# Re-paced key and value pages and decode softmax, with the first attention blocks of the sample output projection moved on the tensor engine

A Trainium2 kernel in raw Bass, reviewed for correctness before it was run.

## The reference

~~~python
import jax, jax.numpy as jnp
from jax import lax
import numpy as np
D_MODEL = 2048
BATCH = 1
SEQ = 512
DEPTH = 1
DEC_BATCH = 8
DEC_SEQ = 1
PAST_LEN = 4096
PAGE_SIZE = 128
MIX_WIDTH = D_MODEL
POOL_WIDTH = D_MODEL // 4
POOL_WINDOWS = (2, 4, 8, 16)
POOL_GROUPS = len(POOL_WINDOWS)
POOL_GROUP_DIM = POOL_WIDTH // POOL_GROUPS
POOL_STATE = max(POOL_WINDOWS) - 1
CONV_WIDTH = D_MODEL // 4
CONV_K = 3
ATT_WIDTH = MIX_WIDTH - POOL_WIDTH - CONV_WIDTH
HEAD_DIM = 128
N_HEADS = ATT_WIDTH // HEAD_DIM
D_FF = ((8 * D_MODEL // 3 + 255) // 256) * 256
FFN_K = 3
QBLOCK = 128
EPS = 1e-6
D_IN = POOL_WIDTH + 3 * CONV_WIDTH + 3 * ATT_WIDTH + N_HEADS
kernel_name = "hybrid_pool_conv_fox_step"
def rms_norm(x, g):
    x32 = x.astype(jnp.float32)
    y = x32 * lax.rsqrt(jnp.mean(x32 * x32, axis=-1, keepdims=True) + EPS)
    return (y * g.astype(jnp.float32)).astype(x.dtype)
def causal_dwconv(z, prev, w):
    t = z.shape[1]
    zz = jnp.concatenate([prev.astype(z.dtype), z], axis=1)
    out = w[0] * zz[:, 0:t]
    for j in range(1, w.shape[0]):
        out = out + w[j] * zz[:, j:j + t]
    return out, zz[:, zz.shape[1] - (w.shape[0] - 1):]
def causal_pool_mix(u, prev, pool_w, pool_scale):
    b, t, _ = u.shape
    p = prev.shape[1]
    zz = jnp.concatenate([prev.astype(u.dtype), u], axis=1)
    cs = jnp.pad(jnp.cumsum(zz.astype(jnp.float32), axis=1), ((0, 0), (1, 0), (0, 0)))
    hi = p + jnp.arange(t) + 1
    means = []
    for g, win in enumerate(POOL_WINDOWS):
        lo = jnp.maximum(hi - win, 0)
        sl = slice(g * POOL_GROUP_DIM, (g + 1) * POOL_GROUP_DIM)
        cnt = (hi - lo).astype(jnp.float32)[None, :, None]
        means.append((cs[:, hi, sl] - cs[:, lo, sl]) / cnt)
    pooled = (jnp.concatenate(means, axis=-1) - u.astype(jnp.float32)).astype(u.dtype)
    y = jnp.einsum('btgc,gcd->btgd', pooled.reshape(b, t, POOL_GROUPS, POOL_GROUP_DIM), pool_w)
    y = y.reshape(b, t, POOL_WIDTH) * pool_scale
    return y, zz[:, zz.shape[1] - POOL_STATE:]
def fox_attend(q, k, v, c_q, c_k, q_pos, k_pos):
    s = jnp.einsum('bqhd,bkhd->bhqk', q, k, preferred_element_type=jnp.float32) * (HEAD_DIM ** -0.5)
    s = s + jnp.transpose(c_q, (0, 2, 1))[:, :, :, None] - jnp.transpose(c_k, (0, 2, 1))[:, :, None, :]
    mask = k_pos[None, :] <= q_pos[:, None]
    s = jnp.where(mask[None, None], s, -jnp.inf)
    p = jax.nn.softmax(s, axis=-1)
    return jnp.einsum('bhqk,bkhd->bqhd', p.astype(v.dtype), v)
def fox_prompt(q, k, v, logf):
    b, s, h, d = q.shape
    c = jnp.cumsum(logf.astype(jnp.float32), axis=1)
    nb = s // QBLOCK
    qb = q.reshape(b, nb, QBLOCK, h, d).transpose(1, 0, 2, 3, 4)
    cb = c.reshape(b, nb, QBLOCK, h).transpose(1, 0, 2, 3)
    starts = jnp.arange(nb) * QBLOCK
    k_pos = jnp.arange(s)
    def block(args):
        qi, ci, st = args
        return fox_attend(qi, k, v, ci, c, st + jnp.arange(QBLOCK), k_pos)
    o = lax.map(block, (qb, cb, starts))
    return o.transpose(1, 0, 2, 3, 4).reshape(b, s, h * d)
def fox_sample(q, k_new, v_new, logf_new, k_past, v_past, logf_past):
    b, t, h, d = q.shape
    p = k_past.shape[1]
    k = jnp.concatenate([k_past.astype(k_new.dtype), k_new], axis=1)
    v = jnp.concatenate([v_past.astype(v_new.dtype), v_new], axis=1)
    logf = jnp.concatenate([logf_past.astype(jnp.float32), logf_new.astype(jnp.float32)], axis=1)
    c = jnp.cumsum(logf, axis=1)
    o = fox_attend(q, k, v, c[:, p:], c, p + jnp.arange(t), jnp.arange(p + t))
    return o.reshape(b, t, h * d)
def hybrid_layer(x, prev_pool, prev_conv, prev_ffn, attn_fn, norm1_g, w_in, b_f, pool_w, pool_scale, conv_w,
                 q_norm_g, k_norm_g, out_norm_g, w_o, norm2_g, w_up, ffn_conv_w, ffn_conv_b, w_down):
    b, t, _ = x.shape
    xn = rms_norm(x, norm1_g)
    proj = xn @ w_in
    o1 = POOL_WIDTH
    o2 = o1 + CONV_WIDTH
    o3 = o2 + CONV_WIDTH
    o4 = o3 + CONV_WIDTH
    o5 = o4 + ATT_WIDTH
    o6 = o5 + ATT_WIDTH
    o7 = o6 + ATT_WIDTH
    u_pool, h_b, h_c, h_x, q, k, v, f_logit = jnp.split(proj, [o1, o2, o3, o4, o5, o6, o7], axis=-1)
    y_pool, pool_state = causal_pool_mix(u_pool, prev_pool, pool_w, pool_scale)
    conv_out, conv_state = causal_dwconv(h_c * h_x, prev_conv, conv_w)
    y_conv = h_b * conv_out
    q = rms_norm(q.reshape(b, t, N_HEADS, HEAD_DIM), q_norm_g)
    k = rms_norm(k.reshape(b, t, N_HEADS, HEAD_DIM), k_norm_g)
    v = v.reshape(b, t, N_HEADS, HEAD_DIM)
    logf = jax.nn.log_sigmoid(f_logit.astype(jnp.float32) + b_f.astype(jnp.float32))
    y_att = attn_fn(q, k, v, logf)
    g_pool, g_conv, g_att = jnp.split(out_norm_g, [POOL_WIDTH, POOL_WIDTH + CONV_WIDTH])
    mix = jnp.concatenate([rms_norm(y_pool, g_pool), rms_norm(y_conv, g_conv), rms_norm(y_att, g_att)], axis=-1)
    x = x + mix @ w_o
    xn2 = rms_norm(x, norm2_g)
    a, gate = jnp.split(xn2 @ w_up, 2, axis=-1)
    a_conv, ffn_state = causal_dwconv(a, prev_ffn, ffn_conv_w)
    x = x + (jax.nn.silu(a_conv + ffn_conv_b) * gate) @ w_down
    return x, pool_state, conv_state, ffn_state, k, v, logf
def setup_inputs(seed: int = 0) -> dict:
    key = jax.random.key(seed)
    ks = jax.random.split(key, 32)
    f32 = jnp.float32
    n_pages = PAST_LEN // PAGE_SIZE
    n_used = DEC_BATCH * n_pages
    n_pool = n_used + max(1, n_used // 4)
    nrm = lambda k, shape: jax.random.normal(k, shape, f32)
    perm = jax.random.permutation(ks[0], n_pool)[:n_used]
    page_table = perm.reshape(DEC_BATCH, n_pages).astype(jnp.int32)
    return {
        "x_prompt": nrm(ks[1], (BATCH, SEQ, D_MODEL)),
        "x_sample": nrm(ks[2], (DEC_BATCH, DEC_SEQ, D_MODEL)),
        "cache_k": nrm(ks[3], (DEPTH, n_pool, PAGE_SIZE, N_HEADS, HEAD_DIM)),
        "cache_v": nrm(ks[4], (DEPTH, n_pool, PAGE_SIZE, N_HEADS, HEAD_DIM)),
        "cache_logf": jax.nn.log_sigmoid(2.5 + nrm(ks[5], (DEPTH, n_pool, PAGE_SIZE, N_HEADS))),
        "state_pool": nrm(ks[6], (DEPTH, DEC_BATCH, POOL_STATE, POOL_WIDTH)),
        "state_conv": nrm(ks[7], (DEPTH, DEC_BATCH, CONV_K - 1, CONV_WIDTH)),
        "state_ffn": nrm(ks[8], (DEPTH, DEC_BATCH, FFN_K - 1, D_FF)),
        "page_table": page_table,
        "norm1_g": 1.0 + 0.05 * nrm(ks[9], (DEPTH, D_MODEL)),
        "w_in": nrm(ks[10], (DEPTH, D_MODEL, D_IN)) * D_MODEL ** -0.5,
        "b_f": jax.random.uniform(ks[11], (DEPTH, N_HEADS), f32, 1.0, 4.0),
        "pool_w": nrm(ks[12], (DEPTH, POOL_GROUPS, POOL_GROUP_DIM, POOL_GROUP_DIM)) * POOL_GROUP_DIM ** -0.5,
        "pool_scale": 1.0 + 0.05 * nrm(ks[13], (DEPTH, POOL_WIDTH)),
        "conv_w": nrm(ks[14], (DEPTH, CONV_K, CONV_WIDTH)) * CONV_K ** -0.5,
        "q_norm_g": 1.0 + 0.05 * nrm(ks[15], (DEPTH, HEAD_DIM)),
        "k_norm_g": 1.0 + 0.05 * nrm(ks[16], (DEPTH, HEAD_DIM)),
        "out_norm_g": 1.0 + 0.05 * nrm(ks[17], (DEPTH, MIX_WIDTH)),
        "w_o": nrm(ks[18], (DEPTH, MIX_WIDTH, D_MODEL)) * MIX_WIDTH ** -0.5,
        "norm2_g": 1.0 + 0.05 * nrm(ks[19], (DEPTH, D_MODEL)),
        "w_up": nrm(ks[20], (DEPTH, D_MODEL, 2 * D_FF)) * D_MODEL ** -0.5,
        "ffn_conv_w": nrm(ks[21], (DEPTH, FFN_K, D_FF)) * FFN_K ** -0.5,
        "ffn_conv_b": 0.02 * nrm(ks[22], (DEPTH, D_FF)),
        "w_down": nrm(ks[23], (DEPTH, D_FF, D_MODEL)) * D_FF ** -0.5,
    }
def reference(x_prompt, x_sample, cache_k, cache_v, cache_logf, state_pool, state_conv, state_ffn, page_table,
              norm1_g, w_in, b_f, pool_w, pool_scale, conv_w, q_norm_g, k_norm_g, out_norm_g, w_o, norm2_g,
              w_up, ffn_conv_w, ffn_conv_b, w_down):
    b, _, _ = x_prompt.shape
    db = x_sample.shape[0]
    past = page_table.shape[1] * PAGE_SIZE
    dt = x_prompt.dtype
    yp, ys = x_prompt, x_sample
    kp_l, vp_l, fp_l, pp_l, cp_l, ffp_l = [], [], [], [], [], []
    ks_l, vs_l, fs_l, ps_l, cs_l, ffs_l = [], [], [], [], [], []
    for l in range(DEPTH):
        w = (norm1_g[l], w_in[l], b_f[l], pool_w[l], pool_scale[l], conv_w[l], q_norm_g[l], k_norm_g[l],
             out_norm_g[l], w_o[l], norm2_g[l], w_up[l], ffn_conv_w[l], ffn_conv_b[l], w_down[l])
        yp, ps, cs, ffs, kk, vv, ff = hybrid_layer(
            yp, jnp.zeros((b, 0, POOL_WIDTH), dt), jnp.zeros((b, CONV_K - 1, CONV_WIDTH), dt),
            jnp.zeros((b, FFN_K - 1, D_FF), dt), fox_prompt, *w)
        kp_l.append(kk); vp_l.append(vv); fp_l.append(ff); pp_l.append(ps); cp_l.append(cs); ffp_l.append(ffs)
        k_past = cache_k[l, page_table].reshape(db, past, N_HEADS, HEAD_DIM)
        v_past = cache_v[l, page_table].reshape(db, past, N_HEADS, HEAD_DIM)
        f_past = cache_logf[l, page_table].reshape(db, past, N_HEADS)
        attn_s = lambda q, k, v, f, kp=k_past, vp=v_past, fpst=f_past: fox_sample(q, k, v, f, kp, vp, fpst)
        ys, ps, cs, ffs, kk, vv, ff = hybrid_layer(ys, state_pool[l], state_conv[l], state_ffn[l], attn_s, *w)
        ks_l.append(kk); vs_l.append(vv); fs_l.append(ff); ps_l.append(ps); cs_l.append(cs); ffs_l.append(ffs)
    return (yp, ys,
            jnp.stack(kp_l), jnp.stack(vp_l), jnp.stack(fp_l), jnp.stack(pp_l), jnp.stack(cp_l), jnp.stack(ffp_l),
            jnp.stack(ks_l), jnp.stack(vs_l), jnp.stack(fs_l), jnp.stack(ps_l), jnp.stack(cs_l), jnp.stack(ffs_l))
_drawn_inputs = setup_inputs
def setup_inputs(seed=0):
    import zlib
    import numpy as np
    out = dict(_drawn_inputs(seed))
    spreads = {}
    factors = {'pool_scale': 2.98, 'ffn_conv_b': 7.335}
    for name, (base, spread) in spreads.items():
        noise = np.random.default_rng([zlib.crc32(name.encode()), seed]).standard_normal(out[name].shape)
        drawn = base * np.exp(spread * noise) if base else spread * noise
        out[name] = __import__('jax').numpy.asarray(drawn.astype(out[name].dtype))
    for name, factor in factors.items():
        out[name] = (out[name] * factor).astype(out[name].dtype)
    return out
~~~

## The kernel before

This version passed the check below.

Parts that the change does not touch are left out, as marked.

~~~python
import concourse.bass as bass
import numpy as np
from concourse import mybir
from contextlib import ExitStack
F32 = mybir.dt.float32
F32R = mybir.dt.float32r
I32 = mybir.dt.int32
ALU = mybir.AluOpType
ACT = mybir.ActivationFunctionType
AX = mybir.AxisListType
P = 128
D_MODEL = 2048
SEQ = 512
DEC = 8
T = SEQ + DEC
HALF = T // 2
HEADS = 8
HD = 128
PAST = 4096
PAGES = PAST // P
POOL_G = 4
POOL_STATE = 15
CONV_T = 4
D_FF = 5632
KT = D_MODEL // P
FT = D_FF // P
FG = 4
GROUPS = FT // FG
EPS = 1e-6
SCALE = HD ** -0.5
MASKED = -1e30
T_U, T_B, T_C, T_X, T_Q, T_K, T_V, T_F = 0, 4, 8, 12, 16, 24, 32, 40
G1, G2, GO, PS, CW, QG, KG, FW, FB = 0, 16, 32, 48, 52, 64, 65, 66, 198
PARAM_ROWS = 66
RAW = 4096
CHUNK = 1024
RING = 4
CHUNKS = 80
MIX0 = CHUNKS + 1
HEAD0 = MIX0 + 12
HSTEP = 7
TAIL = HEAD0 + HEADS * HSTEP
KEY0 = 2
K_RATE = 2
def page_slots():
    keys, values, k_end, v_end = {}, {}, [], []
    for n in range(DEC * PAGES):
        keys.setdefault(KEY0 + n // K_RATE, []).append(n)
    for r in range(DEC):
        k_end.append(KEY0 + (PAGES * (r + 1) - 1) // K_RATE)
    at = 0
    for r in range(DEC):
        at = max(at, k_end[r] + 4)
        done = 0
        while done < PAGES:
            rate = ((2 if at % 2 == 0 else 0) if at < CHUNKS else (2 if at % 3 else 0) if at < k_end[-1] else
                    (4 if at % 2 == 0 else 2))
            take = min(rate, PAGES - done)
            if take:
                values[at] = [r * PAGES + done + i for i in range(take)]
            done += take
            at += 1
        v_end.append(at - 1)
    return keys, values, k_end, v_end
KEYS, VALUES, K_END, V_END = page_slots()
EARLY = TAIL - HSTEP
OUT0 = TAIL + 1
OUT_CHUNKS = 32
SLOTS = OUT0 + OUT_CHUNKS
LAST = V_END[-1]
assert LAST + 4 < SLOTS
def value_places():
    slot_of = {n: s for s, pages in VALUES.items() for n in pages}
    places, held, loads = [], {}, [0] * RING + [DEC * PAGES // RING] * RING
    for n in range(DEC * PAGES):
        b = n % (2 * RING if K_END[-1] < slot_of[n] < TAIL else RING)
        loads[b] += 1
        places.append((b, loads[b], held.get(b, -1)))
        held[b] = n
    return places, max(held.get(b, -1) for b in range(RING, 2 * RING)), loads
V_PLACES, V_WIDE, V_LOADS = value_places()
K_LAST = {s: r for r, s in enumerate(K_END)}
V_LAST = {s: r for r, s in enumerate(V_END)}
MISC = sorted({s + d for s in K_END for d in (1, 2, 4)} | {s + 1 for s in V_END})
MISC_N = {s: n + 1 for n, s in enumerate(MISC)}
def tile_at(t):
    return T_Q + t if t < 8 else t - 8 + ((t - 8) // 16) * 8
class Count:
    def __init__(self, sem):
        self.sem, self.base, self.n = sem, 0, 0
    def inc(self, ins):
        ins.then_inc(self.sem, 1)
        self.n += 1
        return ins
    def value(self):
        return self.base + self.n
    def loop(self, i, start, per):
        self.base, self.n = i * per + start, 0
    def after(self, value):
        self.base, self.n = value, 0
def hybrid_layer_kernel(nc, a, o):
    ctx = ExitStack()
    with ctx:
        def sb(name, shape, dt=F32):
            return ctx.enter_context(nc.sbuf_tensor("t_" + name, shape, dt))
        def sem(name):
            return ctx.enter_context(nc.semaphore(name))
        with nc.sbuf_tensor("t_aux0", [P, KT * T], F32) as aux0:
            pass
        xh = sb("xh", [P, KT, T], F32R)
        with nc.sbuf_tensor("t_aux1", [P, KT * T], F32) as aux1:
# ... lines 112 to 114 left out
        xT = r1[:, :].rearrange("p (k t) -> p k t", k=KT)
        kring = r1[:, 0:RING * 1024].rearrange("p (s n) -> p s n", s=RING)
        vring = r1[:, KT * T - RING * 1024:KT * T].rearrange("p (s n) -> p s n", s=RING)
        with nc.sbuf_tensor("t_auxW", [P, 2 * RAW], F32) as auxW:
            pass
        wraw = sb("wraw", [P, 2, RAW])
        with nc.sbuf_tensor("t_auxH", [P, 4 * CHUNK], F32) as auxH:
            pass
        wh = sb("wh", [P, 4, CHUNK], F32R)
        with nc.sbuf_tensor("t_auxL", [P, 4 * CHUNK], F32) as auxL:
# ... lines 125 to 138 left out
        S = sb("S", [P, PAGES, HEADS])
# ... lines 140 to 146 left out
        sqx = stg[:, 1, 0:KT * DEC]
        maxall = sb("maxall", [P, DEC, HEADS])
        denall = sb("denall", [P, DEC, HEADS])
        ocomb = sb("ocomb", [P, DEC, HEADS])
# ... lines 151 to 163 left out
        with nc.sbuf_tensor("t_work", [P, 8192], F32) as work:
# ... lines 165 to 180 left out
        sel = work[0:DEC, 7688:7944]
        rsx, rsq = maxall[:, 0, :], denall[0:DEC, 0, :]
        osb = work[:, 7168:7680]
        t3a, t3b, t3c = [work[:, 7680 + 64 * i:7744 + 64 * i] for i in range(3)]
        sqS, gS = work[:, 7872:8000], work[:, 8000:8128]
        rsS = work[:, 8128:8152].rearrange("p (g b) -> p g b", g=3)
        ps = ctx.enter_context(nc.psum_tensor("ps", [P, 8, 512], F32))
        def two(ap):
            return ap.rearrange("p (c t) -> p c t", c=2)
        scr = nc.dram_tensor("scr_proj", (40, P, SEQ), F32, kind="Internal").ap()
        scrx = nc.dram_tensor("scr_x", (KT, P, T), F32, kind="Internal").ap()
        scrc = nc.dram_tensor("scr_c", (HEADS, SEQ), F32, kind="Internal").ap()
        scrq = nc.dram_tensor("scr_q", (DEC, HEADS * HD), F32, kind="Internal").ap()
# ... lines 194 to 260 left out
        N_POOL = k_pages.shape[0]
        R_Q, R_IN, R_O, R_F = 0, 4, 20, 28
        T_IN, T_O, T_FF = 8, 40, 56
        N_CONST = 26
        (Q_SQ, Q_TOT, Q_RED, Q_LOG, Q_RS, Q_X, Q_E0, Q_E1, Q_E2, Q_E3, Q_OUT, Q_ROWS, Q_HSQ, Q_SUM, Q_HLOG,
         Q_HRS, Q_DONE, QO_SQ, QO_TOT, QO_RS, QO_N) = range(1, 22)
        PRIME = RING
# ... lines 268 to 330 left out
        OUT_BLOCKS = SEQ // P + 1
# ... lines 332 to 342 left out
        def _(pool):
# ... lines 344 to 396 left out
            def value_loads(pages):
                pages = [n for n in pages if V_PLACES[n][0] < RING]
                numbers = [pool.value_load(ptr[0:1, n:n + 1], min_val=0, max_val=N_POOL - 1) for n in pages]
                for n, g in zip(pages, numbers):
                    b, _, held = V_PLACES[n]
                    pool.wait_ge(v_used, held + 1 + PRIME)
                    pool.dma_start(vring[:, b, :],
                                   v_pages[bass.ds(g, 1), :, :].rearrange("a p n -> (a p) n")).then_inc(v_loaded[b], 16)
            for s in range(SLOTS):
                value_loads(VALUES.get(s, []))
                if s == MIX0 + 12:
                    sample_stores()
            for i in range(RING):
                pool.wait_ge(v_used, DEC * PAGES + i + 1)
                pool.dma_start(vring[:, i, :], w_o_v[:, 10 + i // 2, 1024 * (i % 2):1024 * (i % 2 + 1)])\
                    .then_inc(v_loaded[i], 16)
            pool.wait_ge(z_act, 3)
            for b in range(DEC):
# ... lines 415 to 423 left out
        def _(sp):
# ... lines 425 to 429 left out
            def rows(lo, n, ap):
                at, row = (0, lo) if lo < P else (lo // P, lo % P)
                sp.dma_start(pv[row:row + n, at * P:(at + 1) * P], ap).then_inc(prow_loaded, 16)
            rows(G1, 16, a["norm1_g"][0].rearrange("(k p) -> k p", p=P))
            rows(G2, 16, a["norm2_g"][0].rearrange("(k p) -> k p", p=P))
# ... lines 435 to 453 left out
            def load_raw(n, slot, source, col, k=KT, width=2 * P):
                if n >= 2:
                    sp.wait_ge(w_lo, n * 4 - 4)
                if R_O + 2 <= n <= R_F + 1:
                    sp.wait_ge(ws_full, n - R_O - 1)
                sp.dma_start(wraw[:, slot, :].rearrange("p (k n) -> p k n", k=k),
                             source[:, :, bass.ds(col, width)]).then_inc(w_loaded[slot], 16)
            for n in range(2):
                load_raw(n, n, w_in_v, (T_Q + 4 + 2 * n) * P)
# ... lines 463 to 467 left out
            def page(ring, pages, loads, used, g, r, p):
                sp.wait_ge(used, r * PAGES + (p + 1))
                sp.dma_start(ring[:, p % RING, :],
                             pages[bass.ds(g, 1), :, :].rearrange("a p n -> (a p) n")).then_inc(loads[p % RING], 16)
            sp.wait_ge(small_loaded, 64)
            load_raw(2, 0, w_in_v, (T_Q + 4) * P)
# ... lines 474 to 489 left out
            for s in range(KEY0, SLOTS):
# ... lines 491 to 519 left out
                for n, g in zip(vp, vg):
# ... lines 521 to 525 left out
                    sp.dma_start(kring[:, b - RING, :],
                                 v_pages[bass.ds(g, 1), :, :].rearrange("a p n -> (a p) n")).then_inc(k_loaded[b - RING], 16)
                n, late = divmod(s - OUT0 + 6, 4)
                if late == 0 and 2 <= n < 8:
# ... lines 530 to 535 left out
            sp.wait_ge(ws_full, 8)
            sp.dma_start(wraw[:, 1, :].rearrange("p (k n) -> p k n", k=2), out_rows(8)).then_inc(w_loaded[1], 16)
            sp.wait_ge(v_used, DEC * PAGES + PRIME)
            sp.dma_start(strows, a["state_ffn"].rearrange("l b j (t n) -> t (l b j) n", n=P)).then_inc(g_states, 16)
            sp.wait_ge(w_lo, 4 * R_F + 4)
            sp.dma_start(wraw[:, 0, :].rearrange("p (k n) -> p k n", k=2), out_rows(12)).then_inc(w_loaded[0], 16)
            sp.wait_ge(y_norm, Y_O1)
            sp.dma_start(wraw[:, 1, :].rearrange("p (k n) -> p k n", k=2), out_rows(14)).then_inc(w_loaded[1], 16)
            sp.wait_ge(x2_ready, KT + 1)
            sp.dma_start(xT[:, 8:14, 0:SEQ], work[:, 4096:7168].rearrange("p (k t) -> p k t", k=6)).then_inc(x2_moved, 16)
# ... lines 546 to 548 left out
            def down(i, n, slot, m):
                sp.wait_ge(w_lo, n * 4 - 4)
                rows_ = w_down_v[:, bass.ds(i * FG, FG), 1024 * m:1024 * (m + 1)]
                sp.dma_start(wraw[:, slot, :].rearrange("p (k n) -> p k n", k=FG), rows_).then_inc(w_loaded[slot], 16)
            def ffn_body(i, more):
                n = i * 6 + R_F
# ... lines 555 to 577 left out
        TOTALS = (5, 5, 2)
        mix_groups = [(0, 4, 512), (4, 8, 512), (8, 16, 1024)]
        @block.tensor
        def _(pe):
# ... lines 582 to 615 left out
            def sample_q(n):
                pe.wait_ge(w_loaded[n % 2], 16 * (n // 2 + 1))
                if n == 0:
                    pe.wait_ge(q_step, Q_X)
                for k in range(KT):
                    lane = 32 * (k % 4)
                    last = mm(ps[lane:lane + DEC, 7 - n // 2, 256 * (n % 2):256 * (n % 2 + 1)], xsn[:, k, :],
                              wraw[:, n % 2, 256 * k:256 * (k + 1)], k < 4, k >= KT - 4)
                last.then_inc(q_step, 1)
            sample_q(0)
# ... lines 626 to 629 left out
            def f_part(k):
# ... lines 631 to 637 left out
                if k == 6:
# ... lines 639 to 641 left out
                    last.then_inc(q_step, 1)
            def products(s, u, kt):
                k = kt % 8
                block_h = wh[:, s, k * P:(k + 1) * P]
                block_l = wl[:, s, k * P:(k + 1) * P]
                for w, x in ((block_h, xh), (block_h, xl), (block_l, xh)):
                    for b in range(2):
                        last = mm(ps[:, 2 * u + b, 0:HALF], w, x[:, kt, b * HALF:(b + 1) * HALF],
                                  kt == 0 and w is block_h and x is xh, kt == KT - 1 and w is block_l)
                return last
            def first_tiles(g, t, normed, us, before=None):
                for u in us:
                    pe.wait_ge(acc_free[u], t)
                for kt in range(KT):
                    half = kt // 8
                    if before is not None:
                        before(kt)
                    pe.wait_ge(n_lo, normed + kt + 1)
                    if kt % 8 == 0:
                        pe.wait_ge(w_lo, g + 2 * us[-1] + half + 1)
                    for u in us:
                        last = products(2 * u + half, u, kt)
                        if u == 0 and kt == 7:
                            last.then_inc(w_used, 1)
                last.then_inc(w_used, 2 * len(us) - 1)
# ... lines 667 to 699 left out
            def value_page(r, p):
                b, load, _ = V_PLACES[r * PAGES + p]
                pe.wait_ge((v_loaded + k_loaded)[b], 16 * load)
                buf = vring[:, b, :] if b < RING else kring[:, b - RING, :]
                for c in range(2):
                    lane = 32 * (2 * (p % 2) + c)
                    last = mm(ps[lane:lane + HEADS, 4, :], Eb[:, r * PAGES + p, :], buf[:, c * 512:(c + 1) * 512],
                              p < 2, p >= PAGES - 2)
                last.then_inc(v_used, 1)
            def value_pages(pages):
                for n in pages:
                    r, p = divmod(n, PAGES)
                    if p == 0:
                        pe.wait_ge(c_p, r + 1)
                        if r:
                            pe.wait_ge(o_rows, r)
                        else:
                            pe.wait_ge(o_zero, 1)
                    value_page(r, p)
            def misc(s):
                if s not in MISC_N:
                    return
                if MISC_N[s] > 1:
                    pe.wait_ge(m_read, MISC_N[s] - 1)
                if s - 1 in K_LAST:
                    pe.wait_ge(c_mx, K_LAST[s - 1] + 1)
                    last = tr(ps[0:HEADS, 7, 0:P], mx8[:, :], P)
                if s - 2 in K_LAST:
                    pe.wait_ge(c_dg, K_LAST[s - 2] + 1)
                    last = mm(ps[:, 7, P:P + HEADS], ones[0:HEADS, :], diag[:, :])
                if s - 4 in K_LAST:
                    pe.wait_ge(c_ps, K_LAST[s - 4] + 1)
                    last = mm(ps[:, 7, 136:144], ones[:, :], ps8[:, :])
                if s - 1 in V_LAST:
                    pe.wait_ge(o_rows, V_LAST[s - 1] + 1)
                    for h in range(HEADS):
                        last = mm(ps[:, 7, 144 + h:145 + h], osb[:, (h % 4) * P:(h % 4 + 1) * P], quad[:, h:h + 1])
                last.then_inc(m_written, 1)
            def states():
                for b in range(2):
                    pe.wait_ge(acc_free[b], CHUNKS // 4 + 1)
                pe.wait_ge(p_states, 48)
                for g in range(POOL_G):
                    tr(ps[:, 0, g * 120:(g + 1) * 120], strow[:, g * P:(g + 1) * P], 120)
                    last = tr(ps[:, 1, g * 16:(g + 1) * 16], cstrow[:, g * P:(g + 1) * P], 16)
                last.then_inc(p_tr, 1)
                pe.wait_ge(s_sq, 1)
                mm(ps[:, 6, 0:64], ones[:, :], sm[:, :, :].rearrange("p h b -> p (h b)")).then_inc(s_sum, 1)
            def sample_rows(n):
                src = ((lambda h: kSn[:, h, :]), (lambda h: projS[:, T_V + h, :]))[n]
                if n == 0:
                    pe.wait_ge(s_pd, 1)
                    mm(ps[:, 6, 64:128], ones[:, :], t3p).then_inc(s_sc, 1)
# ... lines 753 to 792 left out
            def head(h, stage):
# ... lines 794 to 826 left out
                if stage == 6:
# ... lines 828 to 831 left out
                    last.then_inc(h_O, 1)
            def out_chunk(c, at, pages):
                t, half = divmod(c, 2)
                u = t % 2
# ... lines 836 to 840 left out
                for k in range(8):
                    kt = 8 * half + k
                    if c < 2:
                        pe.wait_ge(x_lo, kt + 1)
                    block_h = wh[:, c % 4, k * P:(k + 1) * P]
                    block_l = wl[:, c % 4, k * P:(k + 1) * P]
                    for w, x in ((block_h, xh), (block_h, xl), (block_l, xh)):
                        last = mm(ps[:, 2 * u, :], w, x[:, kt, 0:SEQ], kt == 0 and w is block_h and x is xh,
                                  kt == KT - 1 and w is block_l)
                    if k == 7:
                        last.then_inc(w_used, 1)
                    if k == at:
                        value_pages(pages)
            def sample_out(n):
                pe.wait_ge(w_loaded[n % 2], 16 * ((R_O + n) // 2 + 2))
                if n:
                    pe.wait_ge(ws_kept, n)
                else:
                    pe.wait_ge(y_norm, Y_N)
                for k in range(8):
                    lane = 32 * (k % 4)
                    last = mm(ps[lane:lane + DEC, 5, 0:256], gS[:, k * DEC:(k + 1) * DEC],
                              wraw[:, n % 2, 256 * k:256 * (k + 1)], k < 4, k >= 4)
                last.then_inc(ws_full, 1)
            def sample_out_columns(n):
                pe.wait_ge(ws_kept, n + 1)
                for j in range(2):
                    at = (2 * n + j) * DEC
                    last = mm(ps[:, 6, at:at + DEC], wtmp[:, j * P:(j + 1) * P], lane8[:, :])
                last.then_inc(ws_tr, 1)
            def sample_out_attention(k0, rows):
                for k in (k0, k0 + 1):
                    for c in range(4):
# ... lines 874 to 886 left out
            for s in range(2, SLOTS):
# ... lines 888 to 912 left out
                if s in (CHUNKS + 2, CHUNKS + 3):
                    sample_rows(s - CHUNKS - 2)
                if s in (MIX0 + 5, MIX0 + 11):
                    state_rows((s - MIX0 - 5) // 6)
                if pool_slot(s - 1) is not None:
                    pool_mix(pool_slot(s - 1))
                at_head = head_slot(s)
                if len(late) == 4:
                    value_pages(late[:2])
                    late = late[2:]
                if at_head and at_head[1] != 5:
                    head(*at_head)
                if s in (EARLY, EARLY + 2):
                    mix_totals(((s - EARLY) // 2,))
                if s == EARLY + 4:
                    pe.wait_ge(x_log, 2)
                    pe.wait_ge(y_norm, Y_SQ)
                    mm(ps[:, 5, 0:64], ones[:, :], sqS[:, 0:64]).then_inc(y_norm, 1)
                if s == TAIL:
                    pe.wait_ge(h_rowsC, 2 * HEADS)
                    mix_totals((2,))
                if s == LAST + 2:
                    pe.wait_ge(y_norm, YA_SQ)
                    mm(ps[:, 3, 64:128], ones[:, :], sqS[:, 64:128]).then_inc(y_norm, 1)
                value_pages(late)
                if at_head and at_head[1] == 5:
                    head(*at_head)
                misc(s)
            norm(1)
            def first_ffn_tiles(g):
                def between(u, kt):
                    if (u, kt) == (0, 1):
                        pe.wait_ge(y_norm, YA_N)
                        pe.wait_ge(ws_kept, 8)
                        pe.wait_ge(w_loaded[1], 16 * (R_O // 2 + 6))
                        sample_out_attention(8, lambda k, c: wraw[:, 1, 2048 * k + 512 * c:2048 * k + 512 * (c + 1)])
                        for i in range(RING):
                            pe.wait_ge(v_loaded[i], 16 * (V_LOADS[i] + 1))
                        sample_out_attention(10, lambda k, c: vring[:, 2 * k + c // 2, 512 * (c % 2):512 * (c % 2 + 1)])\
                            .then_inc(y_norm, 1)
                    if (u, kt) == (0, 5):
                        pe.wait_ge(w_loaded[0], 16 * (R_F // 2 + 3))
                        sample_out_attention(12, lambda k, c: wraw[:, 0, 2048 * k + 512 * c:2048 * k + 512 * (c + 1)])\
                            .then_inc(y_norm, 1)
                    if (u, kt) == (0, 10):
                        pe.wait_ge(w_loaded[1], 16 * (R_O // 2 + 7))
                        sample_out_attention(14, lambda k, c: wraw[:, 1, 2048 * k + 512 * c:2048 * k + 512 * (c + 1)])\
                            .then_inc(y_norm, 1)
                    if (u, kt) == (0, 13):
                        pe.wait_ge(y_norm, Y_OUT)
                        for t in range(KT):
                            last = mm(ps[:, 7, 256 + t * DEC:256 + (t + 1) * DEC], osb[:, (t % 4) * P:(t % 4 + 1) * P],
                                      ident[:, 32 * (t // 4):32 * (t // 4) + DEC])
                        last.then_inc(y_norm, 1)
                    if (u, kt) == (1, 0):
                        pe.wait_ge(y_norm, Y2_SQ)
                        mm(ps[:, 3, 0:P], ones[:, :], sqS).then_inc(y_norm, 1)
                        pe.wait_ge(g_states, 16)
                        for s in range(2 * DEC):
                            last = tr(ps[:, 6 + s // 11, (s % 11) * FT:(s % 11 + 1) * FT], strows[:, s, :], FT)
                        last.then_inc(g_tr, 1)
                for b in range(2):
                    if b:
                        pe.wait_ge(y_norm, Y2_LO)
                    for u in range(2):
                        if b == 0:
                            pe.wait_ge(acc_free[u], T_FF // 2 + 1)
                            pe.wait_ge(w_lo, g + 2 * u + 2)
                        for kt in range(KT):
                            if b == 0:
                                between(u, kt)
                                if u == 0:
                                    pe.wait_ge(n_lo, KT + kt + 1)
                            c, k = divmod(kt, 8)
                            block_h = wh[:, 2 * u + c, k * P:(k + 1) * P]
                            block_l = wl[:, 2 * u + c, k * P:(k + 1) * P]
                            for w, x in ((block_h, xh), (block_h, xl), (block_l, xh)):
                                last = mm(ps[:, 2 * u + b, 0:HALF], w, x[:, kt, b * HALF:(b + 1) * HALF],
                                          kt == 0 and w is block_h and x is xh, kt == KT - 1 and w is block_l)
                            if b and k == 7:
                                last.then_inc(w_used, 1)
# ... lines 994 to 997 left out
            def down(i, c0, t0, after=None):
                g = i * 24 + 4 * R_F
                for c in range(8):
# ... lines 1001 to 1003 left out
                    for m in range(2):
                        pe.wait_ge(acc_free[m], i * 12 + (t0 + c + 1))
                        for k in range(FG):
                            at = k * 256 + m * P
                            block_h = wh[:, c % 4, at:at + P]
                            block_l = wl[:, c % 4, at:at + P]
                            for w, x in ((block_h, hh), (block_h, hl), (block_l, hh)):
                                for b in range(2):
                                    last = mm(ps[:, 2 * m + b, 0:HALF], w, x[:, k, b * HALF:(b + 1) * HALF],
                                              k == 0 and w is block_h and x is hh, k == FG - 1 and w is block_l)
                        last.then_inc(g_half if m == 0 else w_used, 1)
                    if after is not None:
                        after(c)
            def out_quarter(q):
# ... lines 1018 to 1035 left out
            last.then_inc(z_ffn, 1)
            down(GROUPS - 1, 16, T_FF // 2 + 4, lambda c: out_quarter(c // 2 - 1) if c in (2, 4, 6) else None)
            for m in range(2):
                pe.wait_ge(acc_free[m], (GROUPS - 1) * 12 + (T_FF // 2 + 13))
            out_quarter(3)
        @block.scalar
        def _(act):
# ... lines 1043 to 1104 left out
            def head(g, c, down=False):
                if c % 4 == 0:
                    n = g // 4 + c // 4
                    late = 0 if n <= R_F else (n % 2) + 1
                    act.wait_ge(w_loaded[n % 2], 16 * (n // 2 + 2 + late))
                act.wait_ge(w_used, g + (c + 1))
                copy(blocks(wh, c, down), raw_chunk(c, down)).then_inc(w_hi, 1)
# ... lines 1112 to 1250 left out
            for s in range(SLOTS):
# ... lines 1252 to 1275 left out
                if s in (CHUNKS + 2, CHUNKS + 3):
                    rows_out(s - CHUNKS - 2)
                if s in (MIX0 + 5, MIX0 + 11):
                    rows_out((s - MIX0 - 5) // 3 + 2)
                    rows_out((s - MIX0 - 5) // 3 + 3)
                g = pool_slot(s - 1)
                if g is not None:
                    pool_out(g)
                g = conv_slot(s - 1)
                if g is not None:
                    act.wait_ge(p_y, 2 * g + 1)
                    mix_square(2 * g, g)
# ... lines 1288 to 1302 left out
                if s == EARLY + 6:
# ... lines 1304 to 1306 left out
                    act.activation(rsS[:, 0:2, :], rsS[:, 0:2, :], ACT.Exp, scale=-0.5).then_inc(y_norm, 1)
                if s == TAIL:
                    act.wait_ge(h_done, HEADS)
                    act.wait_ge(x_lo, 8)
# ... lines 1311 to 1314 left out
                    for n in range(2):
                        act.wait_ge(h_stored[n][1], 16 * 4)
                if s == TAIL + 1:
                    for t in range(8, 12):
                        mix_head(t)
# ... lines 1320 to 1323 left out
                if s >= OUT0:
# ... lines 1325 to 1328 left out
                    if c % 4 == 2:
                        n = c // 4
                        act.wait_ge(ws_full, n + 1)
                        if n:
                            act.wait_ge(ws_tr, n)
                        copy(wtmp, ps[:, 5, 0:256]).then_inc(ws_kept, 1)
                if s == LAST + 2:
                    act.wait_ge(s_e, 1)
                    act.activation(t3b, t3b, ACT.Exp).then_inc(s_x, 1)
                    act.activation(t3c, t3c, ACT.Exp).then_inc(s_x, 1)
                if s == LAST + 3:
                    act.wait_ge(y_norm, YA_RED)
                    act.activation(rsS[:, 2, :], rsS[:, 2, :], ACT.Ln, bias=epsc[:, :], scale=1.0 / 1024).then_inc(y_norm, 1)
                    act.wait_ge(y_norm, YA_LOG)
                    act.activation(rsS[:, 2, :], rsS[:, 2, :], ACT.Exp, scale=-0.5).then_inc(y_norm, 1)
                if s in V_LAST:
                    r = V_LAST[s]
                    act.wait_ge(v_used, (r + 1) * PAGES + PRIME)
                    if r:
                        act.wait_ge(m_written, MISC_N[V_END[r - 1] + 1])
                    copy(osb, ps[:, 4, :]).then_inc(o_rows, 1)
                if s - 3 in K_LAST:
                    r = K_LAST[s - 3]
                    act.wait_ge(c_sub, r + 1)
                    probs = Eb[:, r * PAGES:(r + 1) * PAGES, :]
                    act.activation(probs, probs, ACT.Exp).then_inc(c_p, 1)
            out_square(KT - 1)
            rstds((1,))
            heads(1)
            act.wait_ge(y_norm, Y2_RED)
            act.activation(rsS[:, 0, :], rsS[:, 0, :], ACT.Ln, bias=epsc[:, :], scale=1.0 / D_MODEL).then_inc(y_norm, 1)
            act.wait_ge(y_norm, Y2_LOG)
            act.activation(rsS[:, 0, :], rsS[:, 0, :], ACT.Exp, scale=-0.5).then_inc(y_norm, 1)
            act.wait_ge(y_norm, Y2_N)
            copy(xh[:, :, SEQ:T], gS.rearrange("p (k b) -> p k b", k=KT)).then_inc(y_norm, 1)
            act.wait_ge(g_tr, 1)
            act.wait_ge(x2_moved, 32)
            copy(stfT[:, 0:11, :], ps[:, 6, 0:484].rearrange("p (s f) -> p s f", f=FT)).then_inc(g_stT, 1)
            copy(stfT[:, 11:16, :], ps[:, 7, 0:220].rearrange("p (s f) -> p s f", f=FT)).then_inc(g_stT, 1)
            def ffn(i, us, first_down):
                g = i * 24 + 4 * R_F
                for u in us:
                    for c in (2 * u, 2 * u + 1):
                        head(g, 4 + c, down=first_down is not None and 4 + c >= first_down)
                    act.wait_ge(w_used, g + (4 + 2 * u + 2))
                    pair, gate, n = u // 4, (u // 2) % 2, u % 2
                    if not gate:
                        act.wait_ge(g_cv, i * 4 + (2 * pair + n + 1))
                        act.activation(abuf[:, n, 2:2 + T].rearrange("p (c t) -> p c t", c=2),
# ... lines 1378 to 1385 left out
                if first_down == 20:
                    for c in range(8):
                        head(g, 24 + c, down=c < 4)
                elif first_down is not None:
                    act.wait_ge(z_ffn, 1)
                    for n, (lo, hi) in enumerate(((0, 4), (4, 8), (8, 10))):
# ... lines 1392 to 1403 left out
        def _(dve):
# ... lines 1405 to 1438 left out
            def norm(group, between=None):
# ... lines 1440 to 1447 left out
                for t in range(lo, hi):
# ... lines 1449 to 1456 left out
                    if t > lo:
                        rest(t - 1)
                    if between is not None:
                        between(t)
                rest(hi - 1)
            def raw_chunk(c, down):
                raw, q = wraw[:, (c // 4) % 2, :], c % 4
                if down:
                    return raw.rearrange("p (k n) -> p k n", k=FG)[:, :, q * 256:(q + 1) * 256]
# ... lines 1466 to 1539 left out
            def key_page(r, p):
                dve.wait_ge(k_loaded[p % RING], r * (16 * PAGES // RING) + 16 * (p // RING + 1))
                dve.wait_ge(k_used, r * PAGES + (p + PRIME))
                if p == 0:
                    dve.wait_ge(q_loaded[r % 2], 16 * (r // 2 + 1))
                for h in range(HEADS):
                    last = dve.tensor_tensor_reduce(
                        out=junk[:, h * HD:(h + 1) * HD], in0=kring[:, p % RING, h * HD:(h + 1) * HD],
                        in1=qcur[r % 2][:, h * HD:(h + 1) * HD], scale=SCALE, scalar=0.0, op0=ALU.mult, op1=ALU.add,
                        accum_out=S[:, p, h:h + 1])
                last.then_inc(k_used, 1)
            def softmax(s):
                if s - 1 in K_LAST:
                    r = K_LAST[s - 1]
                    dve.wait_ge(k_used, r * PAGES + (PAGES + PRIME))
                    scored = Eb[:, r * PAGES:(r + 1) * PAGES, :]
                    tt(scored, S[:, :, :], scored, ALU.add).then_inc(c_se, 1)
                    dve.wait_ge(c_se, r + 1)
                    dve.tensor_reduce(mx8[:, :], scored.rearrange("p g h -> p h g"), AX.X, ALU.max).then_inc(c_mx, 1)
                last = None
                if s - 1 in MISC_N:
                    dve.wait_ge(m_written, MISC_N[s - 1])
                if s - 2 in K_LAST:
                    last = dve.tensor_reduce(mx1[:, :], ps[0:HEADS, 7, 0:P], AX.X, ALU.max)
                if s - 3 in K_LAST:
                    r = K_LAST[s - 3]
                    last = dve.tensor_copy(maxall[:, r:r + 1, :], ps[:, 7:8, P:P + HEADS])
                if s - 5 in K_LAST:
                    r = K_LAST[s - 5]
                    last = dve.tensor_copy(denall[:, r:r + 1, :], ps[:, 7:8, 136:144])
                if s - 2 in V_LAST:
                    r = V_LAST[s - 2]
                    last = dve.tensor_copy(ocomb[:, r:r + 1, :], ps[:, 7:8, 144:152])
                if last is not None:
                    last.then_inc(m_read, 1)
                    dve.wait_ge(m_read, MISC_N[s - 1])
                if s - 2 in K_LAST:
                    dve.tensor_scalar(diag[:, :], ident[0:HEADS, 0:HEADS], mx1[:, :], None, ALU.mult).then_inc(c_dg, 1)
                if s - 3 in K_LAST:
                    r = K_LAST[s - 3]
                    scored = Eb[:, r * PAGES:(r + 1) * PAGES, :]
                    tt(scored, scored, maxall[:, r:r + 1, :].broadcast_to([P, PAGES, HEADS]),
                       ALU.subtract).then_inc(c_sub, 1)
                if s - 4 in K_LAST:
                    r = K_LAST[s - 4]
                    dve.wait_ge(c_p, r + 1)
                    dve.tensor_reduce(ps8[:, :], Eb[:, r * PAGES:(r + 1) * PAGES, :].rearrange("p g h -> p h g"), AX.X, ALU.add).then_inc(c_ps, 1)
            t3 = [t.rearrange("p (h b) -> p h b", h=HEADS) for t in (t3p, t3o, t3a, t3b, t3c)]
            def sample_keys(j):
                kv = projS[:, T_K:T_K + HEADS, :]
                if j == 0:
                    dve.wait_ge(tile_kept, 40)
                    tt(sm[:, :, :], kv, kv, ALU.mult).then_inc(s_sq, 1)
                if j == 1:
                    dve.wait_ge(s_rs, 1)
                    dve.scalar_tensor_tensor(kSn[:, :, :], kv, par[:, KG:KG + 1], sm[:, :, :], ALU.mult, ALU.mult)\
                       .then_inc(s_kn, 1)
                    dve.wait_ge(s_kn, 1)
                    tt(t3[0], qS[:, :, :], kSn[:, :, :], ALU.mult).then_inc(s_pd, 1)
                if j == 2:
                    dve.wait_ge(s_sc, 1)
                    dve.tensor_scalar(t3[1], ps[:, 6, 64:128].rearrange("p (h b) -> p h b", h=HEADS), SCALE, None,
                                      ALU.mult).then_inc(s_pd, 1)
            def pool_part(g):
                if g == 0:
                    dve.wait_ge(w_used, 4 + CHUNKS)
# ... lines 1606 to 1655 left out
            def prompt_head(h, stage):
# ... lines 1657 to 1671 left out
                if stage == 4:
                    dve.wait_ge(h_S, h + 1)
                    for i in range(4):
                        last = dve.tensor_reduce(nmax[:, i:i + 1], scores_ps(i), AX.X, ALU.max, negate=True)
                    last.then_inc(h_mx, 1)
                if stage == 5:
# ... lines 1678 to 1829 left out
            def conv(i, tile, n, u):
                dve.wait_ge(acc_free[n], i * 12 + (T_FF // 2 + u // 2 + 2))
                A = abuf[:, n, :]
# ... lines 1833 to 1839 left out
                C = cv[:, n, :]
# ... lines 1841 to 1894 left out
_OUTS = [("y_prompt", (1, SEQ, D_MODEL)), ("y_sample", (DEC, 1, D_MODEL)),
# ... lines 1896 to 1901 left out
def kernel(**inputs):
# ... lines 1903 to 1906 left out
    for name, value in inputs.items():
        v = np.ascontiguousarray(value)
        arrays[f"in_{name}"] = v
        a[name] = nc.dram_tensor(f"in_{name}", v.shape, mybir.dt.from_np(v.dtype), kind="ExternalInput").ap()
    for name, shape in _OUTS:
        o[name] = nc.dram_tensor(f"out_{name}", shape, F32, kind="ExternalOutput").ap()
# ... lines 1913 to 1916 left out
~~~

## The change

The change keeps key-page scoring out of the mixing slots 82 to 93, and lets value pages run at the faster rate there because the other work is light. The decode softmax chain is spread over more slots (misc steps at 2, 4 and 7 after the last key page, the exponential at 5, the sum at 6), so that no engine waits on a step another engine has only just begun. The sample projection's attention blocks 8 to 11 leave the first FFN tile and are issued by the tensor engine ahead of `norm(1)`, so the FFN tile starts without those waits.

~~~diff
--- before.py
+++ after.py
@@ -43,18 +43,19 @@
 KEY0 = 2
 K_RATE = 2
 def page_slots():
     keys, values, k_end, v_end = {}, {}, [], []
+    slots = [s for s in range(KEY0, TAIL) if not MIX0 < s <= HEAD0]
     for n in range(DEC * PAGES):
-        keys.setdefault(KEY0 + n // K_RATE, []).append(n)
+        keys.setdefault(slots[n // K_RATE], []).append(n)
     for r in range(DEC):
-        k_end.append(KEY0 + (PAGES * (r + 1) - 1) // K_RATE)
+        k_end.append(slots[(PAGES * (r + 1) - 1) // K_RATE])
     at = 0
     for r in range(DEC):
-        at = max(at, k_end[r] + 4)
+        at = max(at, k_end[r] + 6)
         done = 0
         while done < PAGES:
-            rate = ((2 if at % 2 == 0 else 0) if at < CHUNKS else (2 if at % 3 else 0) if at < k_end[-1] else
+            rate = ((2 if at % 2 == 0 else 0) if at < CHUNKS else (2 if at % 3 else 0) if HEAD0 < at < k_end[-1] else
                     (4 if at % 2 == 0 else 2))
             take = min(rate, PAGES - done)
             if take:
                 values[at] = [r * PAGES + done + i for i in range(take)]
@@ -80,9 +81,9 @@
     return places, max(held.get(b, -1) for b in range(RING, 2 * RING)), loads
 V_PLACES, V_WIDE, V_LOADS = value_places()
 K_LAST = {s: r for r, s in enumerate(K_END)}
 V_LAST = {s: r for r, s in enumerate(V_END)}
-MISC = sorted({s + d for s in K_END for d in (1, 2, 4)} | {s + 1 for s in V_END})
+MISC = sorted({s + d for s in K_END for d in (2, 4, 7)} | {s + 1 for s in V_END})
 MISC_N = {s: n + 1 for n, s in enumerate(MISC)}
 def tile_at(t):
     return T_Q + t if t < 8 else t - 8 + ((t - 8) // 16) * 8
 class Count:
@@ -720,16 +721,16 @@
                 if s not in MISC_N:
                     return
                 if MISC_N[s] > 1:
                     pe.wait_ge(m_read, MISC_N[s] - 1)
-                if s - 1 in K_LAST:
-                    pe.wait_ge(c_mx, K_LAST[s - 1] + 1)
+                if s - 2 in K_LAST:
+                    pe.wait_ge(c_mx, K_LAST[s - 2] + 1)
                     last = tr(ps[0:HEADS, 7, 0:P], mx8[:, :], P)
-                if s - 2 in K_LAST:
-                    pe.wait_ge(c_dg, K_LAST[s - 2] + 1)
+                if s - 4 in K_LAST:
+                    pe.wait_ge(c_dg, K_LAST[s - 4] + 1)
                     last = mm(ps[:, 7, P:P + HEADS], ones[0:HEADS, :], diag[:, :])
-                if s - 4 in K_LAST:
-                    pe.wait_ge(c_ps, K_LAST[s - 4] + 1)
+                if s - 7 in K_LAST:
+                    pe.wait_ge(c_ps, K_LAST[s - 7] + 1)
                     last = mm(ps[:, 7, 136:144], ones[:, :], ps8[:, :])
                 if s - 1 in V_LAST:
                     pe.wait_ge(o_rows, V_LAST[s - 1] + 1)
                     for h in range(HEADS):
@@ -937,20 +938,19 @@
                 value_pages(late)
                 if at_head and at_head[1] == 5:
                     head(*at_head)
                 misc(s)
+                pe.wait_ge(y_norm, YA_N)
+                pe.wait_ge(ws_kept, 8)
+                pe.wait_ge(w_loaded[1], 16 * (R_O // 2 + 6))
+                sample_out_attention(8, lambda k, c: wraw[:, 1, 2048 * k + 512 * c:2048 * k + 512 * (c + 1)])
+                for i in range(RING):
+                    pe.wait_ge(v_loaded[i], 16 * (V_LOADS[i] + 1))
+                sample_out_attention(10, lambda k, c: vring[:, 2 * k + c // 2, 512 * (c % 2):512 * (c % 2 + 1)])\
+                    .then_inc(y_norm, 1)
             norm(1)
             def first_ffn_tiles(g):
                 def between(u, kt):
-                    if (u, kt) == (0, 1):
-                        pe.wait_ge(y_norm, YA_N)
-                        pe.wait_ge(ws_kept, 8)
-                        pe.wait_ge(w_loaded[1], 16 * (R_O // 2 + 6))
-                        sample_out_attention(8, lambda k, c: wraw[:, 1, 2048 * k + 512 * c:2048 * k + 512 * (c + 1)])
-                        for i in range(RING):
-                            pe.wait_ge(v_loaded[i], 16 * (V_LOADS[i] + 1))
-                        sample_out_attention(10, lambda k, c: vring[:, 2 * k + c // 2, 512 * (c % 2):512 * (c % 2 + 1)])\
-                            .then_inc(y_norm, 1)
                     if (u, kt) == (0, 5):
                         pe.wait_ge(w_loaded[0], 16 * (R_F // 2 + 3))
                         sample_out_attention(12, lambda k, c: wraw[:, 0, 2048 * k + 512 * c:2048 * k + 512 * (c + 1)])\
                             .then_inc(y_norm, 1)
@@ -1346,10 +1346,10 @@
                     act.wait_ge(v_used, (r + 1) * PAGES + PRIME)
                     if r:
                         act.wait_ge(m_written, MISC_N[V_END[r - 1] + 1])
                     copy(osb, ps[:, 4, :]).then_inc(o_rows, 1)
-                if s - 3 in K_LAST:
-                    r = K_LAST[s - 3]
+                if s - 5 in K_LAST:
+                    r = K_LAST[s - 5]
                     act.wait_ge(c_sub, r + 1)
                     probs = Eb[:, r * PAGES:(r + 1) * PAGES, :]
                     act.activation(probs, probs, ACT.Exp).then_inc(c_p, 1)
             out_square(KT - 1)
@@ -1558,31 +1558,31 @@
                     dve.tensor_reduce(mx8[:, :], scored.rearrange("p g h -> p h g"), AX.X, ALU.max).then_inc(c_mx, 1)
                 last = None
                 if s - 1 in MISC_N:
                     dve.wait_ge(m_written, MISC_N[s - 1])
-                if s - 2 in K_LAST:
+                if s - 3 in K_LAST:
                     last = dve.tensor_reduce(mx1[:, :], ps[0:HEADS, 7, 0:P], AX.X, ALU.max)
-                if s - 3 in K_LAST:
-                    r = K_LAST[s - 3]
-                    last = dve.tensor_copy(maxall[:, r:r + 1, :], ps[:, 7:8, P:P + HEADS])
                 if s - 5 in K_LAST:
                     r = K_LAST[s - 5]
+                    last = dve.tensor_copy(maxall[:, r:r + 1, :], ps[:, 7:8, P:P + HEADS])
+                if s - 8 in K_LAST:
+                    r = K_LAST[s - 8]
                     last = dve.tensor_copy(denall[:, r:r + 1, :], ps[:, 7:8, 136:144])
                 if s - 2 in V_LAST:
                     r = V_LAST[s - 2]
                     last = dve.tensor_copy(ocomb[:, r:r + 1, :], ps[:, 7:8, 144:152])
                 if last is not None:
                     last.then_inc(m_read, 1)
                     dve.wait_ge(m_read, MISC_N[s - 1])
-                if s - 2 in K_LAST:
+                if s - 3 in K_LAST:
                     dve.tensor_scalar(diag[:, :], ident[0:HEADS, 0:HEADS], mx1[:, :], None, ALU.mult).then_inc(c_dg, 1)
-                if s - 3 in K_LAST:
-                    r = K_LAST[s - 3]
+                if s - 5 in K_LAST:
+                    r = K_LAST[s - 5]
                     scored = Eb[:, r * PAGES:(r + 1) * PAGES, :]
                     tt(scored, scored, maxall[:, r:r + 1, :].broadcast_to([P, PAGES, HEADS]),
                        ALU.subtract).then_inc(c_sub, 1)
-                if s - 4 in K_LAST:
-                    r = K_LAST[s - 4]
+                if s - 6 in K_LAST:
+                    r = K_LAST[s - 6]
                     dve.wait_ge(c_p, r + 1)
                     dve.tensor_reduce(ps8[:, :], Eb[:, r * PAGES:(r + 1) * PAGES, :].rearrange("p g h -> p h g"), AX.X, ALU.add).then_inc(c_ps, 1)
             t3 = [t.rearrange("p (h b) -> p h b", h=HEADS) for t in (t3p, t3o, t3a, t3b, t3c)]
             def sample_keys(j):
~~~

## The check

The check is the build for the chip, then a run in the instruction-level simulator with its race detector on. The run must end, and the outputs must be finite and agree with the reference within bounds. The ways it can end:

A. it passes
B. a data race: two accesses to the same memory (SBUF, PSUM or DRAM) that nothing orders, a PSUM bank conflict among them
C. a semaphore race: a wait that different increments can meet, or an increment or clear that is not ordered with a wait and can change what the wait sees
D. deadlock or hang: instructions wait on each other for ever, whether the build finds the cycle, the simulator stops, or the run times out
E. NaN or inf turns up in an output or on the way
F. wrong values: finite, but they differ from the reference by more than the check allows
G. a read of memory that was never written or still holds another tile's data, or an access out of bounds
H. the build refuses the kernel: no space, an operand or instruction that the hardware rules do not allow, or a check of the builder such as low-precision accumulation
I. the chip stops the program with an error

## The review, before the run

**Moved tensor-engine block (least trust).** The block used to sit under `if (u, kt) == (0, 1):` in `between`, so it ran once, after the slot loop. It now follows `misc(s)` at the indentation of `misc(s)`, one level deeper than `norm(1)`, and no `if` guards it. It is therefore part of the body of `for s in range(2, SLOTS)`. SLOTS is 150 + 32 = 182, so the block is emitted 180 times, first at the end of slot 2.

Tracing slot 2: the tensor engine issues that slot's work and then meets `pe.wait_ge(y_norm, YA_N)`. The increments that lead there come later in the same instruction stream:
- The sum of `sqS[:, 0:64]` increments `y_norm` at `s == EARLY + 4`, which is slot 146.
- The sum of `sqS[:, 64:128]` increments it at `s == LAST + 2`, which is slot 175. ScalarE's `YA_RED` and `YA_LOG` steps and the normalised attention row follow that one.

The engine cannot reach slot 146 while it is held in slot 2, and no other engine makes these increments.

The next waits close the same circle, even if the value of `YA_N`, which is not shown, were small:
- `pe.wait_ge(ws_kept, 8)` needs eight ScalarE copies. Each waits on `ws_full`, which this engine's own `sample_out` raises during the output slots, from 150 on.
- `v_loaded[i]` at `16 * (V_LOADS[i] + 1)` needs the Pool load of `w_o` rows. That load waits on `v_used` at `DEC * PAGES + i + 1`, and `value_page` on this engine raises that count, last in slot 173.

Each engine runs its own stream in order and meets the others only through semaphores, as the Trainium skill's architecture overview says. The other engines therefore drain to their own waits and stop. Had the waits passed, `.then_inc(y_norm, 1)` would run 180 times instead of once and break every later `y_norm` threshold.

**Page slots.** The slot list holds 2..81 and 94..148, which is 135 entries, and the highest index used is 127. There is no index error. K_END is 17, 33, 49, 65, 81, 109, 125, 141.

V_END works out as 54, 82, 93, 116, 140, 151, 162, 173. LAST + 4 = 177 < 182, so the assertion holds.

**Misc slots.** K_END plus 2, 4, 7 and V_END plus 1 meet only at slot 83 (81 + 2 and 82 + 1). `misc(83)` issues both pieces and increments `m_written` once. `softmax(84)` performs both reads and increments `m_read` once. Every misc slot has a read one slot later (offsets 3, 5, 8 and 2), so the counts agree.

**Softmax chain.** Its order, in slots after a row's last key page, is:
- the max at 1
- its transpose at 2
- `diag` at 3
- the broadcast at 4
- the subtract and Exp at 5
- the sum at 6
- the total at 7

`c_mx`, `c_dg`, `c_sub`, `c_p` and `c_ps` each guard the step that follows. Value pages start no earlier than K_END + 6 and wait on `c_p`. This is safe.

**Shared buffers.** `mx8`, `diag` and `ps8` are rewritten at least 16 slots later, after the corresponding `m_read`. `osb` keeps its wait on `m_written`. Bank 7 keeps its wait on `m_read`.

**Rings.** `V_PLACES` opens the key ring to value pages only between K_END[-1] = 141 and TAIL = 149, after the last key page. The load counts are derived from the same tables.

**Shapes, dtypes and numerics.** The moved calls keep the operands and access patterns that built before. The softmax arithmetic is unchanged. Nothing new is refused at the build.

**Races before the stop.** Up to slot 2 the tensor engine's work is the same as before, and the first key pages fall in the same slots. No new unordered access was found there.

Chances: A 2, B 1, C 2, D 92, E 0.5, F 1, G 0.5, H 1, I 0.
Forecast: D.

## The result

The version deadlocked.

~~~text
DeadlockException: Deadlock detected!
simulate(): machine quiescent with 9 timeline(s) still parked — deadlock:
  core 0 I-104: parked on SemWait { wait: SyncWait { sync_type: semaphore, id: 140, ant_name: Some("logf_columns_kept"), wait_mode: sem_ge_imm, wait_value: Some(2), wait_reg: None }, receive_overhead_ns: 8 }
  core 0 I-32353: parked on SemWait { wait: SyncWait { sync_type: semaphore, id: 126, ant_name: Some("weight_chunk_used"), wait_mode: sem_ge_imm, wait_value: Some(8), wait_reg: None }, receive_overhead_ns: 8 }
  core 0 I-32355: parked on DeviceAcquire { device: Engine { engine: Activation, component: WAIT_STAGE }, role: OTHER, parts: DeviceParts { mask: 65535, mode: 0 } }
  core 0 I-32357: parked on DeviceAcquire { device: Engine { engine: Activation, component: WAIT_STAGE }, role: OTHER, parts: DeviceParts { mask: 65535, mode: 0 } }
  core 0 I-32358: parked on DeviceAcquire { device: Engine { engine: Activation, component: WAIT_STAGE }, role: OTHER, parts: DeviceParts { mask: 65535, mode: 0 } }
  core 0 I-34649: parked on SemWait { wait: SyncWait { sync_type: semaphore, id: 124, ant_name: Some("weight_head_ready"), wait_mode: sem_ge_imm, wait_value: Some(8), wait_reg: None }, receive_overhead_ns: 7 }
  core 0 I-34651: parked on DeviceAcquire { device: Engine { engine: DVE, component: WAIT_STAGE }, role: OTHER, parts: DeviceParts { mask: 65535, mode: 0 } }
  core 0 I-3933: parked on SemWait { wait: SyncWait { sync_type: semaphore, id: 125, ant_name: Some("weight_rest_ready"), wait_mode: sem_ge_imm, wait_value: Some(8), wait_reg: None }, receive_overhead_ns: 0 }
  core 0 I-8500: parked on SemWait { wait: SyncWait { sync_type: semaphore, id: 226, ant_name: Some("sample_norm_step"), wait_mode: sem_ge_imm, wait_value: Some(12), wait_reg: None }, receive_overhead_ns: 12 }
  Core 0: ACT waits for PE, PE waits for ACT.
  Core 0: ACT is stuck at I-32353 (Activation, kernel.py:1045): weight_chunk_used (Sem126) is 7 and must be >= 8. PE I-8569 (Matmult, kernel.py:584) would add 1, but comes 66 instructions after I-8500, where PE is stuck; 372 more instructions would add to it.
  Core 0: PE is stuck at I-8500 (EventSemaphore, just before kernel.py:584): sample_norm_step (Sem226) is 0 and must be >= 12. ACT I-33217 (Activation, kernel.py:1305) would add 1, but comes 521 instructions after I-32353, where ACT is stuck; 203 more instructions would add to it.
[cut]
~~~

## The repair

A later version passed the same check. Against the failing version:

~~~diff
--- before.py
+++ after.py
@@ -933,26 +933,26 @@
                     pe.wait_ge(h_rowsC, 2 * HEADS)
                     mix_totals((2,))
                 if s == LAST + 2:
                     pe.wait_ge(y_norm, YA_SQ)
                     mm(ps[:, 3, 64:128], ones[:, :], sqS[:, 64:128]).then_inc(y_norm, 1)
                 value_pages(late)
                 if at_head and at_head[1] == 5:
                     head(*at_head)
                 misc(s)
-                pe.wait_ge(y_norm, YA_N)
-                pe.wait_ge(ws_kept, 8)
-                pe.wait_ge(w_loaded[1], 16 * (R_O // 2 + 6))
-                sample_out_attention(8, lambda k, c: wraw[:, 1, 2048 * k + 512 * c:2048 * k + 512 * (c + 1)])
-                for i in range(RING):
-                    pe.wait_ge(v_loaded[i], 16 * (V_LOADS[i] + 1))
-                sample_out_attention(10, lambda k, c: vring[:, 2 * k + c // 2, 512 * (c % 2):512 * (c % 2 + 1)])\
-                    .then_inc(y_norm, 1)
+            pe.wait_ge(y_norm, YA_N)
+            pe.wait_ge(ws_kept, 8)
+            pe.wait_ge(w_loaded[1], 16 * (R_O // 2 + 6))
+            sample_out_attention(8, lambda k, c: wraw[:, 1, 2048 * k + 512 * c:2048 * k + 512 * (c + 1)])
+            for i in range(RING):
+                pe.wait_ge(v_loaded[i], 16 * (V_LOADS[i] + 1))
+            sample_out_attention(10, lambda k, c: vring[:, 2 * k + c // 2, 512 * (c % 2):512 * (c % 2 + 1)])\
+                .then_inc(y_norm, 1)
             norm(1)
             def first_ffn_tiles(g):
                 def between(u, kt):
                     if (u, kt) == (0, 5):
                         pe.wait_ge(w_loaded[0], 16 * (R_F // 2 + 3))
                         sample_out_attention(12, lambda k, c: wraw[:, 0, 2048 * k + 512 * c:2048 * k + 512 * (c + 1)])\
                             .then_inc(y_norm, 1)
                     if (u, kt) == (0, 10):
                         pe.wait_ge(w_loaded[1], 16 * (R_O // 2 + 7))
~~~

## Why

**The fault.** The moved block begins with these lines, at the indentation of `misc(s)`:

~~~python
                misc(s)
                pe.wait_ge(y_norm, YA_N)
                pe.wait_ge(ws_kept, 8)
~~~

This puts it inside `for s in range(2, SLOTS)` with no guard. SLOTS is 182, so the build emits it 180 times, the first copy at the end of slot 2. Before the change the same lines stood under `if (u, kt) == (0, 1):` and ran after the slot loop.

**Code order, tensor engine.** The block's first copy stands in slot 2. The engine's own steps towards `YA_N` come after it:
- the `sqS[:, 0:64]` sum at `s == EARLY + 4`, slot 146
- the `sqS[:, 64:128]` sum at `s == LAST + 2`, slot 175

The tool places the stuck wait, I-8500, 66 instructions before I-8569, a matmul that would add to `weight_chunk_used`.

**Code order, ScalarE.** The stuck instruction, I-32353, comes 521 instructions before I-33217. The tool gives the latter as kernel.py:1305. By the line marks, and with the earlier hunks cancelling to no shift, that falls in the lines left out under `if s == EARLY + 6:`, slot 148.

**Who waits for whom.**
- The tensor engine waits for `sample_norm_step` to reach 12. It is 0, and the increment the tool names lies behind ScalarE's stuck point.
- ScalarE waits for `weight_chunk_used` to reach 8. It is 7, and the increment the tool names lies behind the tensor engine's stuck point.

The report says the same: "PE waits for ACT", "ACT waits for PE". VectorE is parked on `weight_head_ready` at 8, which ScalarE's `head` raises with its copies into `wh`. That is a consequence and not a second fault.

A `y_norm` of 0 means the tensor engine had not yet passed any `y_norm` wait of 12. The first copy of the block therefore had not been passed, which fits a stop in slot 2.

**The repair.** It moves the same lines out by one indentation level, between the end of the slot loop and `norm(1)`. No wait, operand or threshold changes. The block now runs once, after slots 146 and 175 and after the output slots that feed `ws_kept` and `v_used`. This cures the cycle, because every step the block needs from the tensor engine precedes it in that engine's stream. It also brings `.then_inc(y_norm, 1)` back from 180 increments to one.

**Not involved.** The shown repair leaves the new `page_slots`, the `MISC` offsets, the later softmax steps in `misc` and `softmax`, and ScalarE's `s - 5` all as they were. The repaired version passed with them. Taking the block out of `between` was not the fault either, since the repair does not put it back.

**Not settled.** The value of `YA_N` is not printed; 12 in the message is taken to be it. The lines that name the semaphores are left out too: `sample_norm_step` is taken to be `y_norm`, `weight_chunk_used` to be `w_used` and `weight_head_ready` to be `w_hi`, from their names and the code that uses them. The tool ties I-8500 only to "just before kernel.py:584", which is the line it also gives for the `weight_chunk_used` matmul, so the identification rests on code order and the semaphore value. The 203 further increments of `sample_norm_step` fit a block emitted 180 times, but they are not broken down. No run shows whether the early placement saves time.

## On a chip

It would hang on a chip too. The waits are ordinary semaphore waits in in-order instruction streams, and the increments they need lie behind the waits themselves; the Trainium skill's page on debugging hangs gives unsatisfiable semaphore waits as a cause of kernel hangs. No chip run is shown.

## The review in hindsight

The review chose D, and the run agrees. The deciding step was to read the block's indentation against its neighbours: "at the indentation of `misc(s)`, one level deeper than `norm(1)`, and no `if` guards it". It then placed the increments: slots 146 and 175 against a first wait in slot 2.

The review found a circle through the tensor engine's own later slots. The tool reports a two-engine circle through ScalarE's `weight_chunk_used` wait. Both hold, because the early wait blocks the weight pipeline as well as the later sums. Of where the other engines would stop, the review said that they "drain to their own waits and stop"; it did not name the `weight_chunk_used` wait that held ScalarE.

Its clearance of the page slots, the misc steps and the softmax chain is borne out, since the repaired version keeps those lines and passes.

## What to carry to other kernels

When a block moves from a guarded, run-once place to the end of an unrolled loop, check its indentation against the lines above and below and count how many copies the build emits. For each wait in the first copy, find the increments that it needs. If the same engine makes one of them, or feeds the engine that does, that work must come earlier in its stream than the wait. Increments inside the block multiply with the copies too, so recount every later threshold on that semaphore.
